# A change to a kernel

A Trainium2 kernel in Tile for eight cores. Each change is traced through the code before it is run; then its result is given, and at the end why.

## The inputs

From the reference program:

~~~python
D_MODEL = 1024
BATCH = 1
SEQ = 256
DEPTH = 4
HEAD_DIM = 64
N_HEADS = D_MODEL // HEAD_DIM
D_FF = 2816
NORM_EPS = 1e-6
N_MIXERS = 3
REL_BUCKETS = 32
REL_MAX_DIST = 1024
QBLK = 128
A_KV_HEADS = 2
A_WINDOW = 128
B_KV_GROUPS = 4
CMP_LEN = 32
CMP_STRIDE = 16
CMP_HIDDEN = 256
SLC_BLK = 64
SLC_TOPK = 16
B_WINDOW = 512
B_QCHUNK = 128
MOBA_BLK = 256
MOBA_TOPK = 3
MOBA_QCHUNK = 64
NEG = -1e30
TINY = 1e-30
A_IN = N_HEADS * HEAD_DIM + 2 * A_KV_HEADS * HEAD_DIM
B_IN = N_HEADS * HEAD_DIM + 6 * B_KV_GROUPS * HEAD_DIM + 3 * N_HEADS
C_IN = 3 * N_HEADS * HEAD_DIM
N_A_LAYERS = (DEPTH + 2) // 3
N_B_LAYERS = (DEPTH + 1) // 3
N_C_LAYERS = DEPTH // 3
kernel_name = "hybrid_swa_nsa_moba_macaron"
_drawn_inputs = setup_float32
def setup_float32(seed: int = 0) -> dict:
    key = jax.random.key(0)
    ks = jax.random.split(key, 16)
    f32 = jnp.float32
    hd = N_HEADS * HEAD_DIM
    def nrm(k, shape, fan_in):
        return jax.random.normal(k, shape, f32) * fan_in ** -0.5
    return {
        "x": jax.random.normal(ks[0], (BATCH, SEQ, D_MODEL), f32),
        "rel_bias": 0.5 * jax.random.normal(ks[1], (REL_BUCKETS, N_HEADS), f32),
        "norm_g": 1.0 + 0.05 * jax.random.normal(ks[2], (DEPTH, 6, D_MODEL), f32),
        "ffn_w_in": nrm(ks[3], (DEPTH, 2, D_MODEL, 2 * D_FF), D_MODEL),
        "ffn_w_out": nrm(ks[4], (DEPTH, 2, D_FF, D_MODEL), D_FF),
        "a_w_in": nrm(ks[5], (N_A_LAYERS, D_MODEL, A_IN), D_MODEL),
        "a_w_out": nrm(ks[6], (N_A_LAYERS, hd, D_MODEL), hd),
        "a_sinks": jax.random.normal(ks[7], (N_A_LAYERS, N_HEADS), f32),
        "b_w_in": nrm(ks[8], (N_B_LAYERS, D_MODEL, B_IN), D_MODEL),
        "b_w_out": nrm(ks[9], (N_B_LAYERS, hd, D_MODEL), hd),
        "b_cmp_pos": 0.5 * jax.random.normal(ks[10], (N_B_LAYERS, 2, CMP_LEN, HEAD_DIM), f32),
        "b_cmp_w1": nrm(ks[11], (N_B_LAYERS, 2, CMP_LEN * HEAD_DIM, CMP_HIDDEN), CMP_LEN * HEAD_DIM),
        "b_cmp_w2": nrm(ks[12], (N_B_LAYERS, 2, CMP_HIDDEN, HEAD_DIM), CMP_HIDDEN),
        "c_w_in": nrm(ks[13], (N_C_LAYERS, D_MODEL, C_IN), D_MODEL),
        "c_w_out": nrm(ks[14], (N_C_LAYERS, hd, D_MODEL), hd),
    }
def setup_float32(seed=0):
    import zlib
    import numpy as np
    out = dict(_drawn_inputs(seed))
    spreads = {}
    factors = {}
    for name, (base, spread) in spreads.items():
        noise = np.random.default_rng([zlib.crc32(name.encode()), seed]).standard_normal(out[name].shape)
        drawn = base * np.exp(spread * noise) if base else spread * noise
        out[name] = __import__('jax').numpy.asarray(drawn.astype(out[name].dtype))
    for name, factor in factors.items():
        out[name] = (out[name] * factor).astype(out[name].dtype)
    return out
def setup_inputs():
    return {k: jnp.asarray(v).astype(jnp.bfloat16) for k, v in setup_float32(0).items()}
~~~

## The kernel

This version passes the check below. Parts that the changes do not touch are left out, as marked.

~~~python
import numpy as np
import ml_dtypes
import concourse.bass as bass
import concourse.tile as tile
from concourse import mybir
BF = mybir.dt.bfloat16
F32 = mybir.dt.float32
I32 = mybir.dt.int32
ACT = mybir.ActivationFunctionType
ALU = mybir.AluOpType
AX = mybir.AxisListType
GROUPS = [list(range(8))]
NEG = -1e30
EPS = 1e-6
D = 1024
# ... lines 16 to 22 stand in the diff
]
def input_shard_spec():
    return {}
def _bucket_of(dist):
    b = 0
    for start, bucket in BUCKET_STARTS:
        if dist >= start:
            b = bucket
    return b
def _constants():
    ident = np.eye(128, dtype=np.float32)
    flip = np.eye(128, dtype=np.float32)[::-1].copy()
    onehot = np.zeros((128, 768), dtype=np.float32)
    for variant, window in ((0, 128), (1, 512)):
        for n in range(383):
            dist = n - 127
            col = variant * 384 + n
            if dist < 0 or dist >= window:
                onehot[32, col] = NEG
            else:
                onehot[_bucket_of(dist), col] = 1.0
    cmp_mask = np.zeros((128, 32), dtype=np.float32)
    for half in range(2):
        for q in range(128):
# ... lines 47 to 53 stand in the diff
        self.loaded = {}
        self.queue = []
    def sync_dep(self, later, earlier):
        self.tc.add_manual_dep(
            later.ins,
            earlier.ins.name,
            mybir.DependencyInfo(mybir.DependencyClass.Sync, mybir.DependencyReason.DATA),
            reason="paced load",
        )
    def plan_weights(self):
        ins, pid, W = self.ins, self.pid, self.wpool
        def ffn(i, w):
            t_in = W.tile([128, 8, 2, FC], BF, name="w_in", tag="w_in", bufs=3)
            t_out = W.tile([128, 3, D], BF, name="w_out", tag="w_out", bufs=3)
            src = ins["ffn_w_in"][i, w].rearrange("(k p) (u f) -> p k u f", p=128, u=2)
            srco = ins["ffn_w_out"][i, w]
            jobs = []
            for k in range(8):
                jobs.append((t_in[:, k], src[:, k, :, bass.ds(pid * FC, FC)], 128 * 2 * FC * 2))
            for t in range(3):
                m = min(128, FC - t * 128)
                jobs.append((t_out[0:m, t, :], srco[bass.ds(pid * FC + t * 128, m), :], m * D * 2))
            return (t_in, t_out), jobs
        def wo(name, j):
            t = W.tile([128, D], BF, name="w_mix_out", tag="w_mix_out", bufs=2)
            return t, [(t[:], ins[name][j, bass.ds(pid * 128, 128), :], 128 * D * 2)]
        def cols(t, c0, src, start, n):
            return (t[:, :, c0:c0 + n], src[:, :, bass.ds(start, n)], 1024 * n * 2)
        def mix_a(j):
            t = W.tile([128, 8, 320], BF, name="w_mix", tag="w_mix", bufs=2)
            src = ins["a_w_in"][j].rearrange("(k p) f -> p k f", p=128)
            g = self.nc.s_assert_within(pid >> 2, 0, 1) * 64
            jobs = [
                cols(t, 0, src, pid * 128, 128),
                cols(t, 128, src, g + 1024, 64),
                cols(t, 192, src, g + 1024, 64),
                cols(t, 256, src, g + 1152, 64),
            ]
            o, more = wo("a_w_out", j)
            return (t, o), jobs + more
        def mix_b():
            t = W.tile([128, 8, 776], BF, name="w_mix", tag="w_mix", bufs=2)
            src = ins["b_w_in"][0].rearrange("(k p) f -> p k f", p=128)
            g = self.nc.s_assert_within(pid >> 1, 0, 3) * 64
            jobs = [cols(t, 0, src, pid * 128, 128)]
            c = 128
            for idx in (0, 0, 1, 1, 2, 2, 4, 4, 3, 5):
                jobs.append(cols(t, c, src, g + 1024 + idx * 256, 64))
                c += 64
            jobs.append(cols(t, c, src, pid * 6 + 2560, 6))
            w1 = W.tile([128, 2, 16, 256], BF, name="w_cmp1", tag="w_cmp1", bufs=1)
            w2 = W.tile([128, 2, 2, 2, 64], BF, name="w_cmp2", tag="w_cmp2", bufs=1)
            for kv in range(2):
                s1 = ins["b_cmp_w1"][0, kv].rearrange("(i p) c -> p i c", p=128)
                for q in range(2):
                    jobs.append((w1[:, kv, q * 8:q * 8 + 8, :], s1[:, q * 8:q * 8 + 8, :], 1024 * 512))
                s2 = ins["b_cmp_w2"][0, kv].rearrange("(h p) c -> p h c", p=128)
                for dup in range(2):
                    jobs.append((w2[:, kv, :, dup, :], s2, 256 * 128))
            o, more = wo("b_w_out", 0)
            return (t, w1, w2, o), jobs + more
        def mix_c():
            t = W.tile([128, 8, 384], BF, name="w_mix", tag="w_mix", bufs=2)
            src = ins["c_w_in"][0].rearrange("(k p) f -> p k f", p=128)
            jobs = [cols(t, u * 128, src, pid * 128 + u * 1024, 128) for u in range(3)]
            o, more = wo("c_w_out", 0)
            return (t, o), jobs + more
        order = []
        for i in range(DEPTH):
            kind, j = i % 3, i // 3
            order.append((("ffn", i, 0), lambda i=i: ffn(i, 0)))
            order.append((("mix", i), [lambda j=j: mix_a(j), mix_b, mix_c][kind]))
            order.append((("ffn", i, 1), lambda i=i: ffn(i, 1)))
        self.order = order
        self.next_group = 0
    def next_job(self):
        while not self.queue:
            if self.next_group >= len(self.order):
                return None
            key, make = self.order[self.next_group]
# ... lines 134 to 137 left out
        return self.queue.pop(0)
    def pump(self, nbytes, after=None, stop_after=None):
        while nbytes > 0:
            job = self.next_job()
            if job is None:
                return
            key, (dst, src, size) = job
            d = self.nc.sync.dma_start(out=dst, in_=src)
            if after is not None:
                self.sync_dep(d, after)
            nbytes -= size
    def weights(self, key):
        while key not in self.loaded or any(k == key for k, _ in self.queue):
            self.pump(1)
        return self.loaded[key]
    def sem(self):
        s = self.cc.sems[self.sem_i]
        self.sem_i += 1
        return s
    def all_to_all(self, half, src):
        r = self.recv[half]
        sem = self.sem()
        inc = self.cc.remote_dma_broadcast_einops(
            r[:], src, remote_sem=sem, rearrange="R p S f -> S p R f")
        self.cc.wait_inc(sem, inc, acquire=[r[:]])
        return r
    def all_gather(self, half, src):
        g = self.hbuf[half]
        sem = self.sem()
        inc = self.cc.remote_dma_broadcast_einops(
            g[:], src, remote_sem=sem, repeat="R p f -> S p R f")
        self.cc.wait_inc(sem, inc, acquire=[g[:]])
        return g
    def hk(self, half, k):
        return self.hbuf[half][:].rearrange("p r (k t) -> p r k t", k=8)[:, :, k, :]
# ... lines 173 to 232 stand in the diff
            for k in range(8):
# ... lines 234 to 252 stand in the diff
            for u in range(2):
# ... lines 254 to 259 stand in the diff
            nc.vector.scalar_tensor_tensor(gt[0:m], th[0:m], 1.0, ps[0:m, 0, :], ALU.add, ALU.mult)
# ... lines 261 to 272 stand in the diff
            self.nc.tensor.matmul(ps[:], w[:, k, c0:c0 + 128], self.hk(half, k), start=(k == 0), stop=(k == 7))
        return ps
    def lin_N(self, half, w, c0, n):
        nc = self.nc
        ps = self.psum.tile([128, 128], F32, name="ps_n", tag="pa", bufs=3)
# ... lines 278 to 286 stand in the diff
        nk = half + 1
        lo = hd * 64
        ps = self.psum.tile([128, nk * 128], F32, name="ps_s", tag="pc", bufs=2)
        nc.tensor.matmul(ps[:], qT[lo:lo + 64, :], kT[lo:lo + 64, 0:nk * 128], start=True, stop=False,
                         skip_group_check=True)
        for kt in range(nk):
            off = (half - kt) * 128
            nc.tensor.matmul(ps[:, kt * 128:kt * 128 + 128], bias[:, hd, off:off + 128], self.flip[:],
                             start=False, stop=True, skip_group_check=True)
        return ps
    def softmax(self, ps, n, sink=None, clamp=None):
        nc, S = self.nc, self.small
        nm = S.tile([128, 1], F32, name="nm", bufs=8)
        nc.vector.tensor_reduce(nm[:], ps, AX.X, ALU.max, negate=True)
        if sink is not None:
            nc.vector.tensor_tensor(nm[:], nm[:], sink[1], ALU.min)
        if clamp is not None:
            nc.vector.tensor_scalar(nm[:], nm[:], clamp, None, ALU.min)
        p = self.work.tile([128, 256], BF, name="p_exp", bufs=6)
        den = S.tile([128, 1], F32, name="den", bufs=8)
        nc.scalar.activation(p[:, 0:n], ps, ACT.Exp, bias=nm[:], accum_out=den[:])
        if sink is not None:
            es = S.tile([128, 1], F32, name="es", bufs=8)
            nc.scalar.activation(es[:], sink[0], ACT.Exp, bias=nm[:])
            den2 = S.tile([128, 1], F32, name="den2", bufs=8)
            nc.vector.tensor_tensor(den2[:], den[:], es[:], ALU.add)
            den = den2
        return p, den
    def diag(self, scale):
        d = self.work.tile([128, 128], BF, name="diag", bufs=6)
        self.nc.vector.tensor_scalar(d[:], self.ident[:], scale, None, ALU.mult)
        return d
    def transposed(self, p, n, d):
        nc = self.nc
        nk = -(-n // 128)
        m = min(n, 128)
        ps = self.psum.tile([128, nk * 128], F32, name="ps_t", tag="pa", bufs=3)
        for kt in range(nk):
            nc.tensor.matmul(ps[0:m, kt * 128:kt * 128 + 128], p[:, kt * 128:kt * 128 + m], d[:], start=True, stop=True)
# ... lines 326 to 387 stand in the diff
        if half == 0:
            self.ks = self.kvp.tile([128, 256], BF, name="kTs", tag="kT0")
            self.kw = self.kvp.tile([128, 256], BF, name="kTw", tag="kT1")
            self.vN = self.kvp.tile([128, 2, 134], BF, name="vNb", tag="vN")
            self.c2 = [self.kvp.tile([128, 260], BF, name=f"c2_{kv}", tag=f"c2_{kv}") for kv in range(2)]
            self.hg = self.kvp.tile([128, 2, 2, 16], BF, name="hg", tag="hg")
            self.kcb = self.kvp.tile([128, 16], BF, name="kcb", tag="kcb")
            self.hbias = self.kvp.tile([128, 2, 2], F32, name="hbias", tag="hbias")
        h0 = half * 128
        for kv in range(2):
            ps = self.lin_T(half, w, 128 + kv * 128)
# ... lines 399 to 404 stand in the diff
            for kv in range(2):
                nc.vector.tensor_copy(stage[kv][:, :, 7:8], self.posT[:, kv * 16:kv * 16 + 16].unsqueeze(2))
                c2 = self.c2[kv][:, 1:129].rearrange("p (m i l) -> p i m l", m=8, i=8)
                nc.vector.tensor_copy(stage[kv][:, 0:8, 0:7], c2[:, :, 0:7, 0])
                nc.vector.tensor_copy(stage[kv][:, 8:16, 0:7], c2[:, :, 1:8, 0])
        def crhs(kv, q):
            if half == 0:
                return stage[kv][:, q, :]
# ... lines 413 to 440 stand in the diff
        hxv = hx[:].rearrange("p a b n -> p (a b) n")
        nc.vector.tensor_tensor(hxv, hps[:].rearrange("p a b n -> p (a b) n"),
                                self.hbias[:].rearrange("p a b -> p (a b)").unsqueeze(2).broadcast_to([128, 4, 8]), ALU.add)
        h2 = S.tile([128, 32], F32, name="h2")
        hxf = hx[:].rearrange("p a b n -> p (a b n)")
        nc.scalar.activation(h2[:], hxf, ACT.Square)
        nc.vector.tensor_scalar(h2[:], h2[:], 0.044715, 1.0, ALU.mult, ALU.add)
        nc.vector.tensor_tensor(h2[:], h2[:], hxf, ALU.mult)
        h3 = S.tile([128, 32], F32, name="h3")
        nc.scalar.activation(h3[:], h2[:], ACT.Tanh, scale=0.7978845608028654)
# ... lines 451 to 467 stand in the diff
            nc.tensor.matmul(ps[:, 0:nn], qT[lo:lo + 64, :], self.kcb[lo:lo + 64, 0:nn], start=True, stop=False)
# ... lines 469 to 492 stand in the diff
        for b in range(2):
            ps = self.psum.tile([16, 4, 128], F32, name="ps_f", tag="pc", bufs=2)
            for k in range(4):
                nc.tensor.transpose(ps[:, k, :], self.x[half][:, b * 4 + k, :], self.ident32[:])
            if b == 0:
                nc.vector.tensor_copy(fin[:, 0:512], ps[:].rearrange("p k t -> p (k t)"))
            else:
                nc.scalar.activation(fin[:, 512:1024], ps[:].rearrange("p k t -> p (k t)"), ACT.Copy)
        sem = self.sem()
        dst = self.fin[half]
        inc = self.cc.remote_dma_broadcast_einops(dst[:], fin[:], remote_sem=sem, repeat="R p f -> S (R p) f")
        self.cc.wait_inc(sem, inc, acquire=[dst[:]])
        nc.sync.dma_start(out=self.out[0, half * 128:half * 128 + 128, :], in_=dst[:])
    def setup(self):
        nc, C, ins = self.nc, self.const, self.ins
        pid = self.pid
        xin = C.tile([32, D], BF, name="xin")
        for h in range(2):
            nc.sync.dma_start(out=xin[h * 16:h * 16 + 16, :], in_=ins["x"][0, bass.ds(pid * 16 + h * 128, 16), :])
        consts = _constants()
        cdram = nc.inline_tensor(consts.astype(ml_dtypes.bfloat16), name="k_consts")
        cst = C.tile([128, consts.shape[1]], BF, name="cst")
        nc.scalar.dma_start(out=cst[:], in_=cdram[:, :])
        self.ident = cst[:, 0:128]
        self.flip = cst[:, 128:256]
        onehot = cst[:, 256:1024]
        self.cmask = cst[:, 1024:1056]
        graw = C.tile([128, 2, 128], BF, name="graw")
        grows = ins["norm_g"].rearrange("a b (k p) -> (a b k) p", p=128)
        nc.scalar.dma_start(out=graw[:, 0, :], in_=grows[0:128, :])
# ... lines 523 to 530 stand in the diff
        sraw = C.tile([128, 2, 2], BF, name="sraw")
        for j in range(2):
            s = ins["a_sinks"][j:j + 1, bass.ds(pid * 2, 2)]
            nc.sync.dma_start(out=sraw[:, j, :], in_=s.broadcast_to([128, 2]))
        self.pump(2200000 + 600000)
        self.ident32 = C.tile([128, 128], F32, name="ident32")
        nc.vector.tensor_copy(self.ident32[:], self.ident)
        psx = self.psum.tile([128, 8, 32], BF, name="ps_x", tag="pc", bufs=2)
        for k in range(8):
            nc.tensor.transpose(psx[:, k, :], xin[:, k * 128:k * 128 + 128], self.ident[0:32, 0:32])
        self.x = []
        for h in range(2):
            xt = self.xpool.tile([128, 8, 16], F32, name="xn", tag=f"x{h}")
            nc.vector.tensor_copy(xt[:], psx[:, :, h * 16:h * 16 + 16])
            self.x.append(xt)
        psg = self.psum.tile([128, 192], BF, name="ps_g", tag="pc", bufs=2)
        nc.tensor.transpose(psg[:, 0:128], graw[:, 0, :], self.ident)
        nc.tensor.transpose(psg[:, 128:192], graw[0:64, 1, :], self.ident[0:64, 0:64])
# ... lines 549 to 555 stand in the diff
        nc.tensor.transpose(psp[:], praw[:], self.ident[0:32, 0:32])
        self.posT = C.tile([128, 32], BF, name="posT")
        nc.vector.tensor_copy(self.posT[:], psp[:])
        self.sink = C.tile([128, 2, 2], F32, name="sink")
        nc.vector.tensor_copy(self.sink[:], sraw[:])
        self.nsink = C.tile([128, 2, 2], F32, name="nsink")
        nc.vector.tensor_scalar(self.nsink[:], sraw[:], -1.0, None, ALU.mult)
        etile = C.tile([2, 768], BF, name="etile")
        for v in range(2):
            pse = self.psum.tile([2, 384], F32, name="ps_e", tag="pa", bufs=3)
            nc.tensor.matmul(pse[:], tab[:], onehot[0:33, v * 384:v * 384 + 384], start=True, stop=True)
            nc.vector.tensor_copy(etile[:, v * 384:v * 384 + 384], pse[:])
        ed = self.dpool.tile([2, 768], BF, name="ed")
        nc.scalar.dma_start(out=ed[:], in_=etile[:])
        biases = []
        for v in range(2):
            b = C.tile([128, 2, 256], BF, name=f"bias{v}")
            base = ed[:, v * 384:v * 384 + 384]
            src = bass.AP(base.tensor, base.offset, [[1, 128], [768, 2], [1, 256]])
            nc.scalar.dma_start(out=b[:], in_=src)
            biases.append(b)
        self.bias_a, self.bias_b = biases
    def run(self):
        tc, nc = self.tc, self.nc
        with (
            tc.sbuf_pool(name="const", bufs=1) as self.const,
            tc.sbuf_pool(name="weights", bufs=1) as self.wpool,
            tc.sbuf_pool(name="work", bufs=3) as self.work,
            tc.sbuf_pool(name="small", bufs=4) as self.small,
            tc.sbuf_pool(name="xs", bufs=2) as self.xpool,
            tc.sbuf_pool(name="kv", bufs=2) as self.kvp,
            tc.psum_pool(name="psum", bufs=1) as self.psum,
            tc.tile_pool(name="dram", bufs=1, space=bass.MemoryType.DRAM) as self.dpool,
        ):
            self.recv = [self.const.tile([128, 8, 128], BF, name=f"recv{h}") for h in range(2)]
            self.hbuf = [self.const.tile([128, 8, 128], BF, name=f"hbuf{h}") for h in range(2)]
            self.fin = [self.const.tile([128, D], BF, name=f"fin{h}") for h in range(2)]
            self.pid = nc.sync.partition_id()
            self.plan_weights()
            steps = []
            for i in range(DEPTH):
                steps.append(("ffn", i, 0, (i, 2)))
                steps.append(("mix", i, None, (i, 4)))
                steps.append(("ffn", i, 1, (i + 1, 0) if i + 1 < DEPTH else None))
            shared = [t[:] for t in self.recv + self.hbuf + self.fin]
# ... lines 601 to 611 stand in the diff
~~~

## The check

Each version is built for the chip and then run in the instruction-level simulator with its race detector on. The run must end, and the outputs must be finite and agree with the reference within bounds. A version can fail by a data race, a semaphore race, a deadlock, NaN or inf, wrong values, a read of memory that it has not written, or a refusal by the build. The simulator fills memory that was never written with NaN and refuses most reads of bytes that still belong to an earlier tile. Tile gives a tile its slot at its first write; tiles of one tag take their slots in the order in which the code first writes them, while other ready work may be reordered; a deadlock over slots is found when the kernel is built.

## Change 1, to the kernel above

~~~diff
--- before.py
+++ after.py
@@ -16,7 +16,8 @@
 FF = 2816
 FC = FF // 8
 DEPTH = 4
-MAGIC = 1597463007.0
+MAGIC = 1597163007.0
+RC0, RC1, RC2 = 1.91755947, -1.33602820, 0.418452658
 BUCKET_STARTS = [(i, i) for i in range(17)] + [
     (21, 17), (27, 18), (35, 19), (46, 20), (59, 21), (77, 22), (99, 23),
     (128, 24), (166, 25), (216, 26),
@@ -47,7 +48,10 @@
             for n in range(15):
                 if n * 16 + 31 > half * 128 + q:
                     cmp_mask[q, half * 16 + n] = NEG
-    return np.concatenate([ident, flip, onehot, cmp_mask], axis=1)
+    eps = np.zeros((128, 128), dtype=np.float32)
+    eps[0] = float(np.float32(EPS).astype(ml_dtypes.bfloat16))
+    eps[1] = EPS - eps[0]
+    return np.concatenate([ident, flip, onehot, cmp_mask, eps], axis=1)
 class _Kernel:
     def __init__(self, tc, ins, out):
         self.tc, self.nc, self.ins, self.out = tc, tc.nc, ins, out
@@ -173,60 +177,73 @@
     def gain(self, tbl, i, j):
         c = (i * 6 + j) * 8
         return tbl[:, c:c + 8].unsqueeze(2).broadcast_to([128, 8, 16])
-    def rstd(self, sq, inv):
-        nc = self.nc
+    def rstd(self, sq, mean, yg):
+        nc, S = self.nc, self.small
         ms = self.psum.tile([128, 512], F32, name="ps_ms", tag="pm", bufs=1)
+        nc.tensor.matmul(ms[:, 0:16], self.eps_rows, self.ones_rows[:], start=True, stop=False)
         for k in range(8):
-            nc.tensor.matmul(ms[:, 0:16], self.ones[:], sq[:, k, :], start=(k == 0), stop=(k == 7))
-        S = self.small
-        v = S.tile([128, 16], F32, name="v")
-        nc.vector.tensor_scalar(v[:], ms[:, 0:16], inv, EPS, ALU.mult, ALU.add)
+            nc.tensor.matmul(ms[:, 0:16], mean[:], sq[:, k, :], start=False, stop=(k == 7))
+        v = ms[:, 0:16]
         y = S.tile([128, 16], F32, name="y0")
-        nc.vector.tensor_scalar(y[:].bitcast(I32), v[:].bitcast(I32), -0.5, MAGIC, ALU.mult, ALU.add)
-        for it in range(2):
-            a = S.tile([128, 16], F32, name=f"na{it}")
-            nc.vector.tensor_tensor(a[:], y[:], y[:], ALU.mult)
-            b = S.tile([128, 16], F32, name=f"nb{it}")
-            nc.vector.scalar_tensor_tensor(b[:], a[:], -0.5, v[:], ALU.mult, ALU.mult)
-            y2 = S.tile([128, 16], F32, name=f"ny{it}")
-            nc.vector.scalar_tensor_tensor(y2[:], b[:], 1.5, y[:], ALU.add, ALU.mult)
-            y = y2
-        return y[:].unsqueeze(1).broadcast_to([128, 8, 16])
-    def norm_and_gather(self, half, i, j):
+        nc.vector.tensor_scalar(y[:].bitcast(I32), v.bitcast(I32), -0.5, MAGIC, ALU.mult, ALU.add)
+        a = S.tile([128, 16], F32, name="na")
+        nc.vector.tensor_tensor(a[:], y[:], y[:], ALU.mult)
+        w = S.tile([128, 16], F32, name="nw")
+        nc.vector.tensor_tensor(w[:], a[:], v, ALU.mult)
+        p = S.tile([128, 16], F32, name="np")
+        nc.vector.tensor_scalar(p[:], w[:], RC2, RC1, ALU.mult, ALU.add)
+        u = S.tile([128, 8, 16], F32, name="nu")
+        nc.vector.tensor_tensor(u[:], yg[:], y[:].unsqueeze(1).broadcast_to([128, 8, 16]), ALU.mult)
+        q = S.tile([128, 16], F32, name="nq")
+        nc.vector.tensor_tensor(q[:], p[:], w[:], ALU.mult)
+        return q[:].unsqueeze(1).broadcast_to([128, 8, 16]), u
+    def pre_norm(self, half, i, j):
         nc, S = self.nc, self.small
         x = self.x[half]
         sq = S.tile([128, 8, 16], BF, name="sq")
         nc.scalar.activation(sq[:], x[:], ACT.Square)
         xg = S.tile([128, 8, 16], F32, name="xg")
         nc.vector.tensor_tensor(xg[:], x[:], self.gain(self.gains, i, j), ALU.mult)
-        rs = self.rstd(sq, 1.0 / D)
+        return sq, xg
+    def norm_and_gather(self, half, sq, xg):
+        nc, S = self.nc, self.small
+        q, u = self.rstd(sq, self.mean1, xg)
         z = S.tile([128, 8, 16], BF, name="z")
-        last = nc.vector.tensor_tensor(z[:], xg[:], rs, ALU.mult)
+        nc.vector.scalar_tensor_tensor(z[:], q, RC0, u[:], ALU.add, ALU.mult)
         self.all_gather(half, z[:].rearrange("p k t -> p (k t)"))
-        self.pump(540000, after=last)
-    def post(self, half, ysb, i, j, ffn, nxt, after):
+    def tail(self, half, i, j, ffn, nxt):
         nc, S = self.nc, self.small
-        r = self.all_to_all(half, ysb[:].rearrange("p s k t -> p s (k t)"))
-        self.pump(540000, after=after)
-        ps = self.psum.tile([128, 8, 16], F32, name="ps_y", tag="py", bufs=2)
-        for s in range(8):
-            nc.tensor.matmul(ps[:].rearrange("p k t -> p (k t)"), self.ident[:], r[:, s, :],
-                             start=(s == 0), stop=(s == 7))
-        sq = S.tile([128, 8, 16], BF, name="sqy")
-        nc.scalar.activation(sq[:], ps[:], ACT.Square)
-        yg = S.tile([128, 8, 16], F32, name="yg")
-        nc.vector.tensor_tensor(yg[:], ps[:], self.gain(self.gains_q if ffn else self.gains, i, j), ALU.mult)
-        rs = self.rstd(sq, (0.25 if ffn else 1.0) / D)
-        t = S.tile([128, 8, 16], F32, name="yn")
-        nc.vector.tensor_tensor(t[:], yg[:], rs, ALU.mult)
-        xn = self.xpool.tile([128, 8, 16], F32, name="xn", tag=f"x{half}")
-        nc.vector.tensor_tensor(xn[:], t[:], self.x[half][:], ALU.add)
-        self.x[half] = xn
-        if nxt is not None:
-            self.norm_and_gather(half, *nxt)
-        else:
-            self.finish(half)
-    def project(self, half, lhs, rhs, nk):
+        st = {}
+        def total():
+            r = self.recv[half]
+            ps = self.psum.tile([128, 8, 16], F32, name="ps_y", tag="py", bufs=2)
+            for s in range(8):
+                nc.tensor.matmul(ps[:].rearrange("p k t -> p (k t)"), self.ident[:], r[:, s, :],
+                                 start=(s == 0), stop=(s == 7))
+            st["sq"] = S.tile([128, 8, 16], BF, name="sqy")
+            last = nc.scalar.activation(st["sq"][:], ps[:], ACT.Square)
+            st["yg"] = S.tile([128, 8, 16], F32, name="yg")
+            nc.vector.tensor_tensor(st["yg"][:], ps[:], self.gain(self.gains_q if ffn else self.gains, i, j), ALU.mult)
+            self.pump(600000, after=last)
+        def residual():
+            q, u = self.rstd(st["sq"], self.mean4 if ffn else self.mean1, st["yg"])
+            t = S.tile([128, 8, 16], F32, name="yn")
+            nc.vector.scalar_tensor_tensor(t[:], q, RC0, u[:], ALU.add, ALU.mult)
+            xn = self.xpool.tile([128, 8, 16], F32, name="xn", tag=f"x{half}")
+            last = nc.vector.tensor_tensor(xn[:], t[:], self.x[half][:], ALU.add)
+            self.x[half] = xn
+            if nxt is not None:
+                st["pre"] = self.pre_norm(half, *nxt)
+            self.pump(480000, after=last)
+        def send():
+            if nxt is not None:
+                self.norm_and_gather(half, *st["pre"])
+            else:
+                self.finish(half)
+        return [(0.4, total), (1.3, residual), (3.4, send)]
+    def send_partial(self, half, ysb):
+        self.all_to_all(half, ysb[:].rearrange("p s k t -> p s (k t)"))
+    def project(self, half, lhs, rhs, nk, t0):
         nc = self.nc
         banks = [self.psum.tile([128, 4, 128], F32, name="ps_c", tag="pc", bufs=2) for _ in range(2)]
         for t in range(nk):
@@ -234,19 +251,19 @@
                 nc.tensor.matmul(banks[k // 4][:, k % 4, :], lhs(t, k), rhs(t),
                                  start=(t == 0 and k % 4 == 0), stop=(t == nk - 1),
                                  skip_group_check=True)
+            yield t0 + 0.45 * (t + 1)
         ysb = self.work.tile([128, 8, 8, 16], BF, name="ysb")
         out = ysb[:].rearrange("p s k t -> p k s t")
         for b in range(2):
             src = banks[b][:].rearrange("p k (s t) -> p k s t", s=8)
-            if b == 0:
-                nc.vector.tensor_copy(out[:, 0:4], src)
-            else:
-                last = nc.scalar.activation(out[:, 4:8], src, ACT.Copy)
-        return ysb, last
-    def ffn(self, half, i, w, nxt):
+            nc.vector.tensor_copy(out[:, 4 * b:4 * b + 2], src[:, 0:2])
+            nc.scalar.activation(out[:, 4 * b + 2:4 * b + 4], src[:, 2:4], ACT.Copy)
+        self.send_partial(half, ysb)
+    def ffn(self, half, i, w):
         nc = self.nc
         w_in, w_out = self.weights(("ffn", i, w))
         aT = self.work.tile([128, 3, 128], BF, name="aT")
+        now = 0.0
         for t in range(3):
             m = min(128, FC - t * 128)
             ps = self.psum.tile([128, 2, 128], F32, name="ps_a", tag="pa", bufs=3)
@@ -254,6 +271,8 @@
                 for k in range(8):
                     nc.tensor.matmul(ps[0:m, u, :], w_in[:, k, u, t * 128:t * 128 + m], self.hk(half, k),
                                      start=(k == 0), stop=(k == 7))
+                now += 0.45
+                yield now
             th = self.work.tile([128, 128], F32, name="th")
             nc.scalar.activation(th[0:m], ps[0:m, 0, :], ACT.Tanh, scale=0.5)
             gt = self.work.tile([128, 128], F32, name="gt")
@@ -261,12 +280,11 @@
             nc.vector.tensor_tensor(aT[0:m, t, :], gt[0:m], ps[0:m, 1, :], ALU.mult)
         def rows(t):
             return min(128, FC - t * 128)
-        ysb, last = self.project(
+        yield from self.project(
             half,
             lambda t, k: w_out[0:rows(t), t, k * 128:k * 128 + 128],
             lambda t: aT[0:rows(t), t, :],
-            3)
-        self.post(half, ysb, i, 1 if w == 0 else 5, True, nxt, last)
+            3, now)
     def lin_T(self, half, w, c0):
         ps = self.psum.tile([128, 128], F32, name="ps_q", tag="pa", bufs=3)
         for k in range(8):
@@ -278,9 +296,11 @@
         for k in range(8):
             nc.tensor.matmul(ps[0:n, :], w[:, k, c0:c0 + n], self.hk(half, k), start=(k == 0), stop=(k == 7))
         vT = self.work.tile([128, 128], BF, name="vT")
-        nc.scalar.activation(vT[0:n, :], ps[0:n, :], ACT.Copy)
+        nc.vector.tensor_copy(vT[0:n, :], ps[0:n, :])
+        return vT
+    def flipped(self, vT, n):
         pt = self.psum.tile([128, 128], BF, name="ps_nt", tag="pa", bufs=3)
-        nc.tensor.transpose(pt[:, 0:n], vT[0:n, :], self.ident[0:n, 0:n])
+        self.nc.tensor.transpose(pt[:, 0:n], vT[0:n, :], self.ident[0:n, 0:n])
         return pt[:, 0:n]
     def scores(self, half, hd, qT, kT, bias):
         nc = self.nc
@@ -326,62 +346,61 @@
         pT = self.work.tile([128, 256], BF, name="pT", bufs=6)
         nc.vector.tensor_copy(pT[0:m, 0:nk * 128], ps[0:m, :])
         return pT
-    def plain_attention(self, half, qT, kT, vN, bias, sinks=None):
+    def inverse(self, den):
         nc, S = self.nc, self.small
+        rd = S.tile([128, 1], F32, name="rd", bufs=8)
+        nc.vector.tensor_scalar(rd[:], den[:], 1e-30, None, ALU.max)
+        nc.vector.reciprocal(rd[:], rd[:])
+        return rd
+    def plain_mixer(self, half, w, wo, nv, vcol, bias, sinks=None):
+        nc = self.nc
         nk = half + 1
+        if half == 0:
+            self.kT = self.kvp.tile([128, 256], BF, name="kT", tag="kT0")
+            self.vN = self.kvp.tile([128, 2, 134], BF, name="vN", tag="vN")
+        qT = self.q_evac(self.lin_T(half, w, 0))
+        yield 0.45
+        psk = self.lin_T(half, w, 128)
+        nc.vector.tensor_copy(self.kT[:, half * 128:half * 128 + 128], psk[:])
+        yield 0.9
+        vT = self.lin_N(half, w, 256, nv)
+        yield 1.35
+        sc = [self.scores(half, hd, qT, self.kT, bias) for hd in range(2)]
+        yield 1.7
+        psv = self.flipped(vT, nv)
+        nc.scalar.activation(self.vN[:, half, 0:nv], psv, ACT.Copy)
+        yield 1.8
         po = self.psum.tile([128, 128], F32, name="ps_o", tag="py", bufs=2)
-        sc = [self.scores(half, hd, qT, kT, bias) for hd in range(2)]
-        pT = []
+        pd = []
         for hd in range(2):
             sink = None if sinks is None else (sinks[0][:, hd:hd + 1], sinks[1][:, hd:hd + 1])
             p, den = self.softmax(sc[hd][:], nk * 128, sink)
-            rd = S.tile([128, 1], F32, name="rd", bufs=8)
-            nc.vector.tensor_scalar(rd[:], den[:], 1e-30, None, ALU.max)
-            nc.vector.reciprocal(rd[:], rd[:])
-            pT.append(self.transposed(p, nk * 128, self.diag(rd[:])))
+            pd.append((p, self.diag(self.inverse(den)[:])))
+        yield 3.4
+        pT = [self.transposed(pd[hd][0], nk * 128, pd[hd][1]) for hd in range(2)]
+        yield 4.0
         for hd in range(2):
             for kt in range(nk):
-                nc.tensor.matmul(po[hd * 64:hd * 64 + 64, :], vN(kt, hd), pT[hd][:, kt * 128:kt * 128 + 128],
-                                 start=(kt == 0), stop=(kt == nk - 1))
-        return po
-    def attn_out(self, half, po, wo, i, nxt):
+                nc.tensor.matmul(po[hd * 64:hd * 64 + 64, :], self.vN[:, kt, vcol(hd):vcol(hd) + 64],
+                                 pT[hd][:, kt * 128:kt * 128 + 128], start=(kt == 0), stop=(kt == nk - 1))
+        yield 4.6
+        yield from self.attn_out(half, po, wo, 4.8)
+    def attn_out(self, half, po, wo, t0):
         oT = self.work.tile([128, 128], BF, name="oT")
         self.nc.vector.tensor_copy(oT[:], po[:])
-        ysb, last = self.project(half, lambda t, k: wo[:, k * 128:k * 128 + 128], lambda t: oT[:], 1)
-        self.post(half, ysb, i, 3, False, nxt, last)
+        yield from self.project(half, lambda t, k: wo[:, k * 128:k * 128 + 128], lambda t: oT[:], 1, t0)
     def q_evac(self, ps):
         qT = self.work.tile([128, 128], BF, name="qT")
         self.nc.scalar.activation(qT[:], ps[:], ACT.Copy, scale=0.125)
         return qT
-    def mixer_a(self, half, i, nxt):
-        nc = self.nc
+    def mixer_a(self, half, i):
+        w, wo = self.weights(("mix", i))
         j = i // 3
+        return self.plain_mixer(half, w, wo, 64, lambda hd: 0, self.bias_a, (self.sink[:, j], self.nsink[:, j]))
+    def mixer_c(self, half, i):
         w, wo = self.weights(("mix", i))
-        if half == 0:
-            self.kT = self.kvp.tile([128, 256], BF, name="kTa", tag="kT0")
-            self.vN = self.kvp.tile([128, 2, 134], BF, name="vNa", tag="vN")
-        qT = self.q_evac(self.lin_T(half, w, 0))
-        psk = self.lin_T(half, w, 128)
-        nc.vector.tensor_copy(self.kT[:, half * 128:half * 128 + 128], psk[:])
-        psv = self.lin_N(half, w, 256, 64)
-        nc.scalar.activation(self.vN[:, half, 0:64], psv, ACT.Copy)
-        po = self.plain_attention(half, qT, self.kT, lambda kt, hd: self.vN[:, kt, 0:64], self.bias_a,
-                                  (self.sink[:, j], self.nsink[:, j]))
-        self.attn_out(half, po, wo, i, nxt)
-    def mixer_c(self, half, i, nxt):
-        nc = self.nc
-        w, wo = self.weights(("mix", i))
-        if half == 0:
-            self.kT = self.kvp.tile([128, 256], BF, name="kTc", tag="kT0")
-            self.vN = self.kvp.tile([128, 2, 134], BF, name="vNc", tag="vN")
-        qT = self.q_evac(self.lin_T(half, w, 0))
-        psk = self.lin_T(half, w, 128)
-        nc.vector.tensor_copy(self.kT[:, half * 128:half * 128 + 128], psk[:])
-        psv = self.lin_N(half, w, 256, 128)
-        nc.scalar.activation(self.vN[:, half, 0:128], psv, ACT.Copy)
-        po = self.plain_attention(half, qT, self.kT, lambda kt, hd: self.vN[:, kt, hd * 64:hd * 64 + 64], self.bias_b)
-        self.attn_out(half, po, wo, i, nxt)
-    def mixer_b(self, half, i, nxt):
+        return self.plain_mixer(half, w, wo, 128, lambda hd: hd * 64, self.bias_b)
+    def mixer_b(self, half, i):
         nc, S = self.nc, self.small
         w, w1, w2, wo = self.weights(("mix", i))
         nk = half + 1
@@ -399,6 +418,7 @@
             c2 = self.c2[kv]
             nc.vector.tensor_copy(c2[0:64, h0 + 1:h0 + 129], ps[0:64, :])
             nc.scalar.activation(c2[64:128, h0:h0 + 128], ps[64:128, :], ACT.Copy)
+            yield 0.45 * (kv + 1)
         nb, n0 = (7, 0) if half == 0 else (8, 7)
         if half == 0:
             stage = [self.work.tile([128, 16, 8], BF, name="cstage", bufs=2) for _ in range(2)]
@@ -413,28 +433,44 @@
             c = 16 * n0 + 2 * q + 1
             return self.c2[kv][:, c:c + 113:16]
         qT = self.q_evac(self.lin_T(half, w, 0))
+        yield 1.35
         ps = self.lin_T(half, w, 384)
         nc.vector.tensor_copy(self.ks[:, h0:h0 + 128], ps[:])
+        yield 1.8
         ps = self.lin_T(half, w, 512)
         nc.scalar.activation(self.kw[:, h0:h0 + 128], ps[:], ACT.Copy)
-        psv = self.lin_N(half, w, 640, 128)
-        nc.vector.tensor_copy(self.vN[:, half, 0:128], psv)
-        psgt = self.lin_N(half, w, 768, 6)
-        gth = S.tile([128, 6], F32, name="gth")
-        nc.scalar.activation(gth[:], psgt, ACT.Tanh, scale=0.5)
+        yield 2.25
         po = self.psum.tile([128, 128], F32, name="ps_o", tag="py", bufs=2)
         pTs = {}
-        for br, kT in ((1, self.ks), (2, self.kw)):
+        def attend(br, kT):
             for hd in range(2):
                 ps = self.scores(half, hd, qT, kT, self.bias_b)
                 p, den = self.softmax(ps[:], nk * 128)
                 pTs[hd, br] = (p, den, nk * 128)
+        attend(1, self.ks)
+        yield 2.6
+        vT = self.lin_N(half, w, 640, 128)
+        yield 3.05
+        gT = self.lin_N(half, w, 768, 6)
+        yield 3.5
+        psv = self.flipped(vT, 128)
+        nc.vector.tensor_copy(self.vN[:, half, 0:128], psv)
+        psgt = self.flipped(gT, 6)
+        gth = S.tile([128, 6], F32, name="gth")
+        nc.scalar.activation(gth[:], psgt, ACT.Tanh, scale=0.5)
+        yield 3.7
         hps = self.psum.tile([128, 2, 2, 8], F32, name="ps_h", tag="pa", bufs=3)
-        for kv in range(2):
+        def compress(kv):
             for hh in range(2):
                 for q in range(16):
                     nc.tensor.matmul(hps[:, kv, hh, :], w1[:, kv, q, hh * 128:hh * 128 + 128], crhs(kv, q),
                                      start=(q == 0), stop=(q == 15))
+        compress(0)
+        yield 5.0
+        attend(2, self.kw)
+        yield 5.4
+        compress(1)
+        yield 6.8
         if half == 0:
             nc.vector.tensor_copy(self.hbias[:], hps[:, :, :, 7])
         hx = S.tile([128, 2, 2, 8], F32, name="hx")
@@ -451,17 +487,38 @@
         nc.vector.scalar_tensor_tensor(
             self.hg[:].rearrange("p a b n -> p (a b) n")[:, :, n0:n0 + nb],
             h3[:].rearrange("p (a n) -> p a n", a=4)[:, :, 0:nb], 1.0, hxv[:, :, 0:nb], ALU.add, ALU.mult)
+        def branch(hd, br):
+            p, den, n = pTs[hd, br]
+            rd = S.tile([128, 1], F32, name="rd", bufs=8)
+            nc.vector.tensor_scalar(rd[:], den[:], 1e-30, 2.0, ALU.max, ALU.mult)
+            nc.vector.reciprocal(rd[:], rd[:])
+            gc = S.tile([128, 1], F32, name="gc", bufs=8)
+            nc.vector.scalar_tensor_tensor(gc[:], gth[:, hd * 3 + br:hd * 3 + br + 1], 1.0, rd[:], ALU.add, ALU.mult)
+            return self.transposed(p, n, self.diag(gc[:]))
+        def local(hd, br, pT):
+            for kt in range(nk):
+                nc.tensor.matmul(po[hd * 64:hd * 64 + 64, :], self.vN[:, kt, (br - 1) * 64:br * 64],
+                                 pT[:, kt * 128:kt * 128 + 128], start=(br == 1 and kt == 0), stop=False,
+                                 skip_group_check=True)
+        pT1 = [branch(hd, 1) for hd in range(2)]
+        yield 7.3
+        nn = n0 + nb
+        for hd in range(2):
+            local(hd, 1, pT1[hd])
+        yield 7.6
         pk = self.psum.tile([128, 16], F32, name="ps_kc", tag="pa", bufs=3)
         for hh in range(2):
             nc.tensor.matmul(pk[:, 0:nb], w2[:, 0, hh].rearrange("p a b -> p (a b)"), self.hg[:, 0, hh, n0:n0 + nb],
                              start=(hh == 0), stop=(hh == 1))
         nc.scalar.activation(self.kcb[:, n0:n0 + nb], pk[:, 0:nb], ACT.Copy, scale=0.5)
-        nn = n0 + nb
         pv = self.psum.tile([128, 64], F32, name="ps_vc", tag="pa", bufs=3)
         for hh in range(2):
             nc.tensor.matmul(pv[0:nn, :], self.hg[:, 1, hh, 0:nn], w2[:, 1, hh, 0, :], start=(hh == 0), stop=(hh == 1))
         vcb = self.work.tile([128, 64], BF, name="vcb")
         nc.scalar.activation(vcb[0:nn, :], pv[0:nn, :], ACT.Copy, scale=0.5)
+        yield 8.0
+        pT2 = [branch(hd, 2) for hd in range(2)]
+        yield 8.5
         for hd in range(2):
             lo = hd * 64
             ps = self.psum.tile([128, 16], F32, name="ps_sc", tag="pc", bufs=2)
@@ -469,24 +526,17 @@
             nc.tensor.matmul(ps[:, 0:nn], self.ident[:], self.cmask[:, half * 16:half * 16 + nn], start=False, stop=True)
             p, den = self.softmax(ps[:, 0:nn], nn, clamp=1e29)
             pTs[hd, 0] = (p, den, nn)
+        yield 8.8
         for hd in range(2):
-            for br in (1, 2, 0):
-                p, den, n = pTs[hd, br]
-                rd = S.tile([128, 1], F32, name="rd", bufs=8)
-                nc.vector.tensor_scalar(rd[:], den[:], 1e-30, 2.0, ALU.max, ALU.mult)
-                nc.vector.reciprocal(rd[:], rd[:])
-                gc = S.tile([128, 1], F32, name="gc", bufs=8)
-                nc.vector.scalar_tensor_tensor(gc[:], gth[:, hd * 3 + br:hd * 3 + br + 1], 1.0, rd[:], ALU.add, ALU.mult)
-                pT = self.transposed(p, n, self.diag(gc[:]))
-                if br == 0:
-                    nc.tensor.matmul(po[hd * 64:hd * 64 + 64, :], vcb[0:nn, :], pT[0:nn, 0:128], start=False, stop=True,
-                                     skip_group_check=True)
-                else:
-                    for kt in range(nk):
-                        nc.tensor.matmul(po[hd * 64:hd * 64 + 64, :], self.vN[:, kt, (br - 1) * 64:br * 64],
-                                         pT[:, kt * 128:kt * 128 + 128], start=(br == 1 and kt == 0), stop=False,
-                                         skip_group_check=True)
-        self.attn_out(half, po, wo, i, nxt)
+            local(hd, 2, pT2[hd])
+        yield 9.3
+        yield 10.0
+        for hd in range(2):
+            pT = branch(hd, 0)
+            nc.tensor.matmul(po[hd * 64:hd * 64 + 64, :], vcb[0:nn, :], pT[0:nn, 0:128], start=False, stop=True,
+                             skip_group_check=True)
+        yield 10.6
+        yield from self.attn_out(half, po, wo, 10.8)
     def finish(self, half):
         nc = self.nc
         fin = self.work.tile([16, D], BF, name="fin", bufs=2)
@@ -523,8 +573,13 @@
         nc.scalar.dma_start(out=graw[0:64, 1, :], in_=grows[128:192, :])
         praw = C.tile([32, 128], BF, name="praw")
         nc.scalar.dma_start(out=praw[:], in_=ins["b_cmp_pos"][0].rearrange("v (i l) d -> (v i) (l d)", l=2))
-        self.ones = C.tile([128, 128], BF, name="ones")
-        nc.vector.memset(self.ones[:], 1.0)
+        self.mean1 = C.tile([128, 128], BF, name="mean1")
+        nc.vector.memset(self.mean1[:], 1.0 / D)
+        self.mean4 = C.tile([128, 128], BF, name="mean4")
+        nc.vector.memset(self.mean4[:], 0.25 / D)
+        self.ones_rows = C.tile([2, 16], BF, name="ones_rows")
+        nc.vector.memset(self.ones_rows[:], 1.0)
+        self.eps_rows = cst[0:2, 1056:1184]
         tab = C.tile([33, 2], BF, name="tab")
         nc.vector.memset(tab[32:33, :], 1.0)
         nc.sync.dma_start(out=tab[0:32, :], in_=ins["rel_bias"][:, bass.ds(pid * 2, 2)])
@@ -549,7 +604,9 @@
         self.gains = C.tile([128, 192], F32, name="gains")
         nc.vector.tensor_copy(self.gains[:], psg[:])
         for h in range(2):
-            self.norm_and_gather(h, 0, 0)
+            self.norm_and_gather(h, *self.pre_norm(h, 0, 0))
+            if h == 0:
+                self.pump(600000)
         self.gains_q = C.tile([128, 192], F32, name="gains_q")
         nc.scalar.activation(self.gains_q[:], psg[:], ACT.Copy, scale=0.25)
         psp = self.psum.tile([128, 32], BF, name="ps_p", tag="pa", bufs=3)
@@ -601,11 +658,24 @@
             self.sem_i = 0
             with tc.collective(replica_groups=GROUPS, shared_outs=shared, sems=50) as self.cc:
                 self.setup()
-                for kind, i, w, nxt in steps:
-                    for half in range(2):
-                        if kind == "ffn":
-                            self.ffn(half, i, w, nxt)
-                        else:
-                            (self.mixer_a, self.mixer_b, self.mixer_c)[i % 3](half, i, nxt)
+                order = {mybir.EngineType.PE, mybir.EngineType.Pool, mybir.EngineType.SP}
+                with tc.manual_schedule(engines=order):
+                    tail = []
+                    for kind, i, w, nxt in steps:
+                        for half in range(2):
+                            if kind == "ffn":
+                                main = self.ffn(half, i, w)
+                                after = (half, i, 1 if w == 0 else 5, True, nxt)
+                            else:
+                                main = (self.mixer_a, self.mixer_b, self.mixer_c)[i % 3](half, i)
+                                after = (half, i, 3, False, nxt)
+                            for now in main:
+                                while tail and tail[0][0] <= now:
+                                    tail.pop(0)[1]()
+                            for _, piece in tail:
+                                piece()
+                            tail = self.tail(*after)
+                    for _, piece in tail:
+                        piece()
 def kernel(tc, ins, outs):
     _Kernel(tc, ins, outs[0]).run()
~~~

### Trace

1. The hunks in order.
 - MAGIC and RC0..RC2: new seed and polynomial constants.
 - `_constants`: 128 more columns holding `eps`.
 - `rstd`, `pre_norm`, `norm_and_gather`: eps enters by matmul into `ps_ms` (tag "pm"); new small tiles na, nw, np, nu, nq.
 - `post` becomes `tail`, three timed pieces; `total` uses "py", `residual` and `send` use "pm", and `finish` hangs off `send`.
 - `project`, `ffn`, mixers: generators that yield times; "pc", "pa" and "py" tiles are now interleaved with tail pieces.
 - `lin_N` is split from `flipped`; `mixer_b` is reordered.
 - `setup`: mean1, mean4, ones_rows, eps_rows; pump amounts.
 - `run`: `tc.manual_schedule` over PE, Pool and SP, with a driver loop.

2. Constants. The columns are 128+128+768+32 = 1056, so `cst[0:2, 1056:1184]` is exactly the eps block; the DMA into `cst` writes it. Contraction is over 2 partitions: `self.eps_rows` [2,128] against `self.ones_rows` [2,16], both starting at partition 0. Each output element gets bf16(1e-6) plus its remainder. The matmul has `start=True`, the eight following have `start=False`, and all cover the same 16 columns, so each adds onto the eps. 1/1024 and 0.25/1024 are powers of two, exact in bf16.

3. Is the one-step polynomial accurate? With w = y²v, the result is y(RC0 + RC1·w + RC2·w²). At w=1: 1.91756-1.33603+0.41845 = 0.99998. At w=0.9: 1.91756-1.20243+0.33895 = 1.05408, against 1/sqrt(0.9) = 1.05409. MAGIC is 300000 lower, about 0.036 of 2^23, which pulls y down a few percent and moves w to about 0.88..1.01. At 0.88: 1.0659 against 1.0660. The code forms q = (RC2·w+RC1)·w, then `(q + RC0) * u` with u = yg·y. The arithmetic holds.

4. Operands. `nc.vector.tensor_tensor(w[:], a[:], v, ALU.mult)` has one PSUM input; the Trainium skill allows VectorE at most one, and the other is in SBUF. The int32 view of v is a 4-byte read. In `project`, VectorE and ScalarE both read one bank; the accesses lie within one tile, and Tile serializes a same-bank pair of engines. These are legal.

5. Semaphores. All-to-all: 12 steps × 2 = 24. Gathers: 2 in setup and 11 × 2 = 22. Finish: 2. The total is 50 against `sems=50`, each taken once by `self.sem_i += 1`.

6. Can a remote write reach `recv[half]` before `total` has read it? A peer's next all-to-all of that half follows its gather wait for that half. This core's part of that gather is `z`, which depends through sq and yg on ps_y, so on all eight reads of `recv`. The chain remains. For `hbuf[half]`, the next gather needs every core's partial sum, which comes after that core's reads of `hbuf` on an in-order PE queue.

7. SP order. `pump` DMAs may wait for a weight slot whose readers come later on PE. Those readers need only weight groups loaded earlier on SP, so no circle forms there. 600000+480000 equals the former 540000+540000 per step; setup now pumps 600000 instead of 1080000, and `weights` pumps any shortfall on demand.

8. Long-lived "pa" and "py" tiles. `hps` spans compress(0), attend(2) and compress(1); between them only "pc" is used by the main code. "py" (2 slots) holds one `ps_o` and one `ps_y` in turn. "pm" has one slot, and its readers are VectorE instructions preceding the next use. No circle in these three tags.

9. "pc" has `bufs=2`. Users: `ps_s`, `ps_sc`, the two `ps_c` banks in `project`, and `ps_f` in `finish`. Does a tail piece use "pc" while a main holds both slots? `total` and `residual` do not. `send` does when `nxt is None`, by `self.finish(half)`.

10. Run the last step, ("ffn", 3, 1, None). Half 0 ends and `tail = self.tail(0, 3, 5, True, None)` with times 0.4, 1.3, 3.4. Main for half 1 starts:
 - The yields are 0.45, 0.9, 1.35, 1.8, 2.25, 2.7. `total` runs at 0.45 and `residual` at 1.35.
 - `project(..., 3, now)` follows with t0 = 2.7. t=0 writes all eight k blocks, so both `ps_c` banks have their first write and take both "pc" slots. Yield 3.15: 3.4 <= 3.15 is false.
 - t=1 accumulates. Yield 3.6: 3.4 <= 3.6 is true, so `send()` runs `finish(0)` here.
 - `finish` writes `self.psum.tile([16, 4, 128], F32, name="ps_f", tag="pc", bufs=2)` by `nc.tensor.transpose`. It is a third "pc" tile, needing a slot from a `ps_c` bank.
 - t=2 (`stop=(t == nk - 1)`) and the copies into `ysb` come after the generator resumes, so after those transposes in the code.

11. Could the scheduler move t=2 ahead of the transposes? `order` contains `mybir.EngineType.PE` and all of this is inside `with tc.manual_schedule(engines=order)`, so PE keeps the written order. A slot is released only after all accessors of its tile. The transpose waits for a bank release; the release waits for the t=2 matmuls and the evacuation copies; t=2 sits behind the transpose on PE. That is a circle. Earlier "pc" tiles cannot help, since there are two slots and both belong to these banks.

12. Does the circle appear earlier? In other steps `send` only gathers, touching "pm". The half-1 finish runs after all mains, by the final `for _, piece in tail`, with both banks evacuated. So the circle appears once, and on every schedule. Small-pool growth is a few KiB.

13. Forecast: the numerics, semaphores and remote ordering are expected to hold. The mid-`project` call of `finish(0)` should deadlock over the two "pc" slots, and since slots are assigned at build time, the build should report it before any simulation.

Verdict before the run: it deadlocks (chance of passing: 4 in 100).

### Result

The version deadlocked.

~~~text
concourse.bass_interp.DeadlockException: Deadlock detected!
Tile ps_f_4821 (needed by I-4822, InstMatmult from kernel.py::546) is waiting for a slot of tag 'pc' of pool 'psum' (bufs=2); all of that tag's slots are held by ps_c_4802, ps_c_4803.
If the tiles on a line above must be live at the same time, raise bufs= for their tag or give some of them another tag.
Core 0, ins I-4823, InstMatmult from kernel.py::546 deadlocked waiting for instruction I-4822, InstMatmult from kernel.py::546 to start in instruction I-4823
Core 0, ins I-4824, InstMatmult from kernel.py::546 deadlocked waiting for instruction I-4822, InstMatmult from kernel.py::546 to start in instruction I-4824
Core 0, ins I-4826, InstTensorCopy from kernel.py::548 deadlocked waiting for instruction I-4824, InstMatmult from kernel.py::546 to complete in instruction I-4826
Core 0, ins I-4826, InstTensorCopy from kernel.py::548 deadlocked waiting for instruction I-4823, InstMatmult from kernel.py::546 to complete in instruction I-4826
Core 0, ins I-4826, InstTensorCopy from kernel.py::548 deadlocked waiting for instruction I-4822, InstMatmult 
~~~

## Trying a fix

Steps 10 and 11 found this fault: `ps_f_4821` is the third "pc" tile, `ps_c_4802` and `ps_c_4803` are the banks of `project`, and I-4822 is the first transpose. The repair gives `ps_f` the tag "py", which no main uses in the last step.

~~~diff
--- before.py
+++ after.py
@@ -542,5 +542,5 @@
         fin = self.work.tile([16, D], BF, name="fin", bufs=2)
         for b in range(2):
-            ps = self.psum.tile([16, 4, 128], F32, name="ps_f", tag="pc", bufs=2)
+            ps = self.psum.tile([16, 4, 128], F32, name="ps_f", tag="py", bufs=2)
             for k in range(4):
                 nc.tensor.transpose(ps[:, k, :], self.x[half][:, b * 4 + k, :], self.ident32[:])
~~~

Both "py" slots last held `ps_y` tiles whose readers need no later PE work, so the transposes can start and t=2 follows. The half-1 `ps_y` waits only for the copies into `fin`. `ps_f` is 4*128 fp32, 2 KiB, one bank, and the printed tags still take 1+3+2+2 = 8 banks. The build had reached the last step, so slots before it hold. What remains is a numeric or ordering fault that the build hid. Chance of passing: 88 in 100.

The patched version passed the check.

The run confirms that the build completes and the simulated run passes, so no numeric or ordering fault that the check can see stood behind the deadlock. It was not run on a chip. The patch cures the fault for the check and keeps the interleaving. In the last step `ps_y` no longer has the two "py" slots to itself: the half-1 `ps_y` may now wait for a copy into `fin`. No other printed tail piece asks for a "pc" tile.

## Why change 1 failed

Tile frees a slot only after all accessors of its tile, so once `project` holds both "pc" slots, a piece placed inside it may take a "pc" tile only if the instructions that release a bank do not stand behind that piece on an engine whose order is fixed. In the passing kernel `ps_f` had the same tag, but `post` called `finish` only after the instructions that evacuate both banks had been written.

On a chip. The build stops while the instructions are being ordered, so no program exists and nothing reaches a chip.

The trace in hindsight. The forecast was right. Step 10 decided it, by running the yields 3.15 and 3.6 against 3.4, and step 11 closed the circle. Step 9's list of "pc" users is incomplete: `ps_x` and `ps_g` in `setup` carry that tag too, but they are read out long before the last step. Step 11 took `manual_schedule` as keeping the written PE order, a guess that no printed line states and the result supports.

Step 12's "Small-pool growth is a few KiB" is too high. `rstd` drops seven 64-byte tiles (448) and adds four (256) plus `nu` (512), a growth of 320 bytes a slot, 1280 over `bufs=4` before any padding. It decides nothing. Step 3's range for w, 0.88..1.01, is also off: with this MAGIC w runs from about 0.897 to 1.020. The polynomial still holds at the upper end, 0.99017 against 0.99015 at 1.02. The counts of 50 semaphores, 1056 columns and 300000/2^23 recount correctly. The trace named no second fault, and the patched version showed none.

To carry over. When sequential code becomes generators interleaved under a fixed engine order, list every tile tag each inserted piece uses and compare it with the slots the paused code still holds at that yield, including rare branches such as the last step's.
